# A change to a kernel

A Trainium2 kernel in raw Bass. Each change is traced through the code before it is run; then its result is given, and at the end why.

## The inputs

From the reference program:

~~~python
D_MODEL = 2048
BATCH = 1
SEQ = 256
DEPTH = 1
GRID_W = 64
NA_HEADS = 8
NA_HEAD_DIM = 128
NA_WIDTH = NA_HEADS * NA_HEAD_DIM
NA_MAX_ROWS = 8
NA_COLS = 16
S5_GROUP = 16
S5_GROUPS = 64
S5_WIDTH = S5_GROUP * S5_GROUPS
S5_STATE = 64
D_FF = 256 * (-(-8 * D_MODEL // (3 * 256)))
IN_COLS = 3 * NA_WIDTH + S5_WIDTH + 2 * D_MODEL
LN_EPS = 1e-5
DEEPNORM_ALPHA = (2.0 * DEPTH) ** 0.25
DEEPNORM_BETA = (8.0 * DEPTH) ** -0.25
kernel_name = "hybrid_natten_s5_gated_deepnorm"
_drawn_inputs = setup_inputs
def setup_inputs(seed: int = 0) -> dict:
    key = jax.random.key(seed)
    ks = jax.random.split(key, 32)
    f32 = jnp.float32
    L = DEPTH
    nrm = lambda k, shape, sc: jax.random.normal(k, shape, f32) * sc
    n = jnp.arange(S5_STATE, dtype=f32)
    return {
        "x": nrm(ks[0], (BATCH, SEQ, D_MODEL), 1.0),
        "w_in": nrm(ks[1], (L, D_MODEL, IN_COLS), D_MODEL ** -0.5),
        "b_gate": nrm(ks[2], (L, 2 * D_MODEL), 0.02),
        "na_rpb": nrm(ks[3], (L, NA_HEADS, 2 * NA_MAX_ROWS - 1, 2 * NA_COLS - 1), 0.1),
        "w_na_out": nrm(ks[4], (L, NA_WIDTH, D_MODEL), NA_WIDTH ** -0.5),
        "s5_a_re": -0.5 + nrm(ks[5], (L, 2, S5_GROUPS, S5_STATE), 0.01),
        "s5_a_im": math.pi * n + nrm(ks[6], (L, 2, S5_GROUPS, S5_STATE), 0.01),
        "s5_log_dt": jax.random.uniform(ks[7], (L, 2, S5_GROUPS), f32, math.log(1e-3), math.log(1e-1)),
        "s5_b_re": nrm(ks[8], (L, 2, S5_GROUPS, S5_STATE, S5_GROUP), (2 * S5_GROUP) ** -0.5),
        "s5_b_im": nrm(ks[9], (L, 2, S5_GROUPS, S5_STATE, S5_GROUP), (2 * S5_GROUP) ** -0.5),
        "s5_c_re": nrm(ks[10], (L, 2, S5_GROUPS, S5_GROUP, S5_STATE), (2 * S5_STATE) ** -0.5),
        "s5_c_im": nrm(ks[11], (L, 2, S5_GROUPS, S5_GROUP, S5_STATE), (2 * S5_STATE) ** -0.5),
        "s5_d": nrm(ks[12], (L, S5_GROUPS, S5_GROUP), 1.0),
        "w_glu": nrm(ks[13], (L, S5_WIDTH, S5_WIDTH), S5_WIDTH ** -0.5),
        "b_glu": nrm(ks[14], (L, S5_WIDTH), 0.02),
        "w_s5_out": nrm(ks[15], (L, S5_WIDTH, D_MODEL), S5_WIDTH ** -0.5),
        "w_out": nrm(ks[16], (L, D_MODEL, D_MODEL), DEEPNORM_BETA * D_MODEL ** -0.5),
        "ln1_g": 1.0 + nrm(ks[17], (L, D_MODEL), 0.02),
        "ln1_b": nrm(ks[18], (L, D_MODEL), 0.02),
        "w_ffn_gate": nrm(ks[19], (L, D_MODEL, D_FF), D_MODEL ** -0.5),
        "w_ffn_up": nrm(ks[20], (L, D_MODEL, D_FF), D_MODEL ** -0.5),
        "w_ffn_down": nrm(ks[21], (L, D_FF, D_MODEL), DEEPNORM_BETA * D_FF ** -0.5),
        "ln2_g": 1.0 + nrm(ks[22], (L, D_MODEL), 0.02),
        "ln2_b": nrm(ks[23], (L, D_MODEL), 0.02),
    }
def setup_inputs(seed=0):
    import zlib
    import numpy as np
    out = dict(_drawn_inputs(seed))
    spreads = {}
    factors = {'b_gate': 52.792,
     'na_rpb': 8.0,
     's5_a_re': 64.0,
     's5_a_im': 60.592,
     's5_log_dt': 62.0,
     's5_b_re': 64.0,
     's5_b_im': 64.0,
     's5_c_re': 64.0,
     's5_c_im': 64.0,
     'b_glu': 56.612,
     'ln1_g': 2.712,
     'ln1_b': 2.726,
     'ln2_g': 8.015,
     'ln2_b': 8.153}
    for name, (base, spread) in spreads.items():
        noise = np.random.default_rng([zlib.crc32(name.encode()), seed]).standard_normal(out[name].shape)
        drawn = base * np.exp(spread * noise) if base else spread * noise
        out[name] = __import__('jax').numpy.asarray(drawn.astype(out[name].dtype))
    for name, factor in factors.items():
        out[name] = (out[name] * factor).astype(out[name].dtype)
    return out
~~~

## The kernel

This version passes the check below. Parts that the changes do not touch are left out, as marked.

~~~python
from contextlib import ExitStack
import numpy as np
import concourse.bass as bass
from concourse import mybir
F32 = mybir.dt.float32
F32R = mybir.dt.float32r
I32 = mybir.dt.int32
ALU = mybir.AluOpType
ACT = mybir.ActivationFunctionType
AX = mybir.AxisListType
P = 128
T = 256
TT = T // P
D = 2048
KD = D // P
HEADS = 8
# ... lines 17 to 21 left out
NW = HEADS * DH
SW = 1024
KS = SW // P
# ... lines 25 to 27 left out
DFF = 5632
KF = DFF // P
EPS = 1e-5
ALPHA = 2.0 ** 0.25
# ... lines 32 to 37 stand in the diff
RAW = 4
SPL = 3
PER_F = 12
TILES = 8
# ... lines 42 to 45 left out
H_U = 0
H_V = H_U + 2 * KS
H_LOOP = H_V + 2 * KS
H_NA1 = H_LOOP + PER_F * HEADS
H_GLU = H_NA1 + 8
H_NA2 = H_GLU + 8
H_S5O = H_NA2 + 8
H_WO = H_S5O + KD
H_FF = H_WO + 4 * (KD // 2)
H_DN = H_FF + 4 * KF
H_END = H_DN + 4 * (KF // 2)
N_U, N_V, N_LOOP = 0, 8, 12
N_NA1 = N_LOOP + 6 * HEADS
N_GLU, N_NA2, N_S5O = N_NA1 + 8, N_NA1 + 16, N_NA1 + 24
N_WO = N_S5O + KD
N_FF = N_WO + 8
N_DN = N_FF + 2 * KF
U_ORDER = [(0, 0), (1, 0), (2, 0), (0, 1), (1, 1), (2, 1)] + [(n, h) for n in range(3, KS) for h in range(2)]
# ... lines 64 to 66 left out
U_EVAC = [i + LAG for i, (_, h) in enumerate(U_ORDER) if h == 1]
# ... lines 68 to 74 left out
def build(nc, wstream, xT, xtok, b_rows, c_rows, params, bias, cols, lnrows, out):
    ctx = ExitStack()
    with ctx:
        B0 = (nc.sbuf_base + 63) // 32 * 32
        def at(name, shape, dt, kb):
            return nc.alloc_sbuf_tensor_at(name, shape, dt, offset=B0 + int(kb * 1024))
        def sem(name):
            return ctx.enter_context(nc.semaphore(name))
        raw = at("raw", [P, RAW, HC], F32, 0)
        whi = at("whi", [P, SPL, HC], F32R, 16)
        wlo = at("wlo", [P, SPL, HC], F32R, 28)
        act16 = at("act16", [P, KD, 2, T], F32R, 40)
# ... lines 87 to 94 stand in the diff
        gs = at("gs", [P, KD, T], F32, 114)
        xraw = at("xraw", [P, KD, T], F32, 98)
        cm_all = at("cm_all", [P, KS, 3, TILES, 32], F32, 98)
        vout = at("vout", [P, TT, 512], F32, 122)
        ctmp = at("ctmp", [P, 2, 2 * TILES, 32], F32, 126)
        b_all = at("b_all", [P, KS, 512], F32, 74)
        b_lo_all = at("b_lo_all", [P, KS, 512], F32R, 74)
        b_hi_all = at("b_hi_all", [P, KS, 512], F32R, 133.75)
        u_all = at("u_all", [P, KS, 2, T], F32R, 149.75)
        c_all = at("c_all", [P, KS, 512], F32, 165.75)
        scratch = at("scratch", [P, 32, GROUPS], F32, 181.75)
        base_all = at("base_all", [P, GROUPS, BASE], F32, 190)
        base = at("base", [P, 2, TILES, BASE], F32, 130)
# ... lines 108 to 111 left out
        cmat = at("cmat", [P, 2, 3, TILES, 32], F32, 149.75)
        vcur = at("vcur", [P, 2, TT, DH], F32, 155.75)
        qk = at("qk", [P, 2, 2, T], F32, 157.75)
        bm = at("bm", [P, 2, TT, T], F32, 161.75)
        S = at("S", [P, TT, T], F32, 165.75)
        PT = at("PT", [P, TT, T], F32, 167.75)
        sm = at("sm", [P, 4, TT], F32, 169.75)
# ... lines 119 to 125 left out
        act8b = at("act8b", [P, KS, 2, T], F32R, 130)
        mid = at("mid", [P, KF, 2, T], F32R, 74)
        hp = at("hp", [P, TT, D], F32, 162)
        lnrow = at("lnrow", [P, 2, D], F32, 178)
# ... lines 130 to 135 left out
        b_dram = nc.dram_tensor("b_dram", [P, KS, 2, 512], F32, kind="Internal").ap()
        u_dram = nc.dram_tensor("u_dram", [P, KS, 2, T], F32, kind="Internal").ap()
        cm_dram = nc.dram_tensor("cm_dram", [P, KS, 3 * TILES * 32], F32, kind="Internal").ap()
        v_dram = nc.dram_tensor("v_dram", [T, NW], F32, kind="Internal").ap()
        raw_landed = [sem(f"raw_landed{i}") for i in range(RAW)]
        hi_ready, lo_ready, w_used = sem("hi_ready"), sem("lo_ready"), sem("w_used")
        uv_copied, loop_copied, res_added = sem("uv_copied"), sem("loop_copied"), sem("res_added")
        x_landed = [sem(f"x_landed{i}") for i in range(XP)]
        x_hi, x_lo = sem("x_hi"), sem("x_lo")
        col_landed, par_landed = sem("col_landed"), sem("par_landed")
        const_step = sem("const_step")
        par_step, par_done, tab_step, base_stored = sem("par_step"), sem("par_done"), sem("tab_step"), sem("base_stored")
        v_stored = [sem("v_stored0"), sem("v_stored1")]
        b_landed, b_hi, b_lo, b_stored = [sem(f"b_landed{i}") for i in range(4)], sem("b_hi"), sem("b_lo"), sem("b_stored")
        u_hi, u_lo, u_stored = sem("u_hi"), sem("u_lo"), sem("u_stored")
        c_landed, cm_step, cm_neg, cm_stored = [sem(f"c_landed{i}") for i in range(4)], sem("cm_step"), sem("cm_neg"), sem("cm_stored")
        cm_staged, u3_staged = [sem("cm_staged0"), sem("cm_staged1")], [sem("u3_staged0"), sem("u3_staged1")]
        u3_ready, b3_ready = sem("u3_ready"), sem("b3_ready")
        b3_staged = [sem("b3_staged_fwd"), sem("b3_staged_bwd")]
        base_staged = [sem("base_staged0"), sem("base_staged1")]
        v_staged = [sem("v_staged0"), sem("v_staged1")]
        bias_staged = [sem("bias_staged0"), sem("bias_staged1")]
        bu_ready, bu_read = sem("bu_ready"), sem("bu_read")
        w_turned, z_ready = sem("w_turned"), sem("z_ready")
        tab_prod, tab_half, tab_ready = sem("tab_prod"), sem("tab_half"), sem("tab_ready")
        prod_ready, y_done, fin_step = sem("prod_ready"), sem("y_done"), sem("fin_step")
        sc_ready, soft_step, exp_ready, sum_inv = sem("sc_ready"), sem("soft_step"), sem("exp_ready"), sem("sum_inv")
        p_ready, tr_ready, pt_ready, pv_done = sem("p_ready"), sem("tr_ready"), sem("pt_ready"), sem("pv_done")
        att_hi, att_lo = sem("att_hi"), sem("att_lo")
        gelu_done, ys_hi, ys_lo = sem("gelu_done"), sem("ys_hi"), sem("ys_lo")
        ga_sig, gs_sig, na_gated = sem("ga_sig"), sem("gs_sig"), sem("na_gated")
# ... lines 167 to 174 stand in the diff
        ln2_dve, ln2_pool, stored = sem("ln2_dve"), sem("ln2_pool"), sem("stored")
        block = ctx.enter_context(nc.Block())
        def bank_of(n):
            if n < N_V:
# ... lines 179 to 186 stand in the diff
                return (n - N_FF) % 6
            return (6 + n - N_DN) % 8
        def bank_before(n):
            return next((o for o in range(n - 1, -1, -1) if bank_of(o) == bank_of(n)), None)
        def taken(n):
            if n < N_LOOP:
                return uv_copied, n + 1
            if n < N_NA1:
                return loop_copied, n - N_LOOP + 1
            if n < N_GLU:
                return na_gated, n - N_NA1 + 1
# ... lines 198 to 209 left out
        def _(sp):
            def load(m, c):
                if not (isinstance(m, int) and 12 * m + c < RAW):
                    sp.wait_ge(lo_ready, 12 * m + (c - RAW + 1))
                sp.dma_start(raw[:, c % RAW, :], wstream[bass.ds(12 * m + c, 1), :, :].rearrange("o p n -> p (o n)")
                             ).then_inc(raw_landed[c % RAW], 16)
            def stage_u(f, p):
                for r, h in enumerate((0, 1, 0)):
                    sp.dma_start(u3_f32[32 * r:32 * r + 32, p, :, :], u_dram[:, bass.ds(f, 1), h, :]
                                 .rearrange("(q p) o n -> p q (o n)", p=32)).then_inc(u3_staged[p], 16)
            def stage(f, p):
                sp.dma_start(cmat[:, p, :, :, :].rearrange("p a b c -> p (a b c)"), cm_dram[:, bass.ds(f, 1), :]
                             .rearrange("p o n -> p (o n)")).then_inc(cm_staged[p], 16)
                sp.dma_start(bm[:, p, :, :], bias[bass.ds(f, 1), :, :].rearrange("o p (t n) -> p (o t) n", t=TT)
                             ).then_inc(bias_staged[p], 16)
                if not (isinstance(f, int) and f < 2):
                    sp.dma_start(base[:, p, :, :], base_dram[:, bass.ds(TILES * f, TILES), :]).then_inc(base_staged[p], 16)
                    sp.dma_start(vcur[:, p, :, :], v_dram[:, bass.ds(DH * f, DH)].rearrange("(t p) n -> p t n", p=P)
                                 ).then_inc(v_staged[p], 16)
            def stage_b(f, d):
                for r, h in enumerate((0, 0, 1)):
                    sp.dma_start(b3_f32[32 * r:32 * r + 32, d, :, :], b_dram[:, bass.ds(f, 1), h, 256 * d:256 * d + 256]
                                 .rearrange("(q p) o n -> p q (o n)", p=32)).then_inc(b3_staged[d], 16)
            for i in range(XP):
                sp.dma_start(xraw[:, 2 * i:2 * i + 2, :], xT[:, 2 * i:2 * i + 2, :]).then_inc(x_landed[i], 16)
                if i in X_TO_W:
                    load(0, X_TO_W[i])
            sp.dma_start(col[:, :], cols).then_inc(col_landed, 16)
            for c in range(RAW, H_LOOP):
                load(0, c)
                if c in (4, 6, 8, 10):
                    g = (c - 4) // 2
                    sp.dma_start(b_all[:, 2 * g:2 * g + 2, :], b_rows[:, 2 * g:2 * g + 2, :]).then_inc(b_landed[g], 16)
                if c in (12, 14, 16, 18):
                    g = (c - 12) // 2
                    sp.dma_start(c_all[:, 2 * g:2 * g + 2, :], c_rows[:, 2 * g:2 * g + 2, :]).then_inc(c_landed[g], 16)
                if c == 27:
                    sp.wait_ge(b_stored, 16 * KS)
                    sp.wait_ge(u_stored, 16 * KS)
# ... lines 249 to 252 left out
            def passes(k, last):
                for p in range(2):
                    for j in range(PER_F):
                        first = p == 0 and isinstance(k, int) and k == 0
                        if j == 3 and first:
                            sp.wait_ge(cm_stored, 16 * (KS // 2))
                            sp.wait_ge(base_stored, 16)
                            stage(0, 0)
                        if j == 2 and not first:
                            sp.wait_ge(bu_ready, TILES * (2 * k + p))
                            stage_b(2 * k + p, 1)
                        if j == 10 and not (p == 1 and last):
                            if not first:
                                sp.wait_ge(fin_step, 2 * (2 * k + p))
                                sp.wait_ge(att_lo, 2 * k + p)
                            stage_u(2 * k + p + 1, 1 - p)
                            stage(2 * k + p + 1, 1 - p)
                        if j == 11 and not (p == 1 and last):
                            sp.wait_ge(bu_ready, TILES * (2 * k + p) + 4)
# ... lines 272 to 274 left out
            with sp.Fori(1, HEADS // 2 - 1) as k:
                passes(k, False)
            passes(HEADS // 2 - 1, True)
# ... lines 278 to 286 stand in the diff
            n0 = (H_END - H_FF - 4) // 12
            c0 = H_FF + 4
            with sp.Fori(0, n0 // 2) as m:
                for c in range(c0, c0 + 12):
                    load(m, c)
            sp.wait_ge(h_step, 4)
            for r in range(2):
                sp.dma_start(lnrow[:, r, :], lnrows[2 + r:3 + r, :].to_broadcast([P, D])).then_inc(ln2_landed, 16)
            with sp.Fori(n0 // 2, n0) as m:
# ... lines 296 to 299 left out
            for i in LN2_STORES:
                if i in LN2_DVE:
                    sp.wait_ge(ln2_dve, LN2_DVE.index(i) + 1)
                else:
                    sp.wait_ge(ln2_pool, LN2_POOL.index(i) + 1)
                t, b = i // 4, slice(i % 4 * 512, i % 4 * 512 + 512)
                sp.dma_start(out[t * P:(t + 1) * P, b], hp[:, t, b]).then_inc(stored, 16)
            sp.wait_ge(stored, 16 * len(LN2_STORES))
        @block.gpsimd
        def _(pool):
            pool.memset(ident[:, :], 0.0).then_inc(const_step, 1)
            pool.memset(eps1[:, :], EPS).then_inc(const_step, 1)
# ... lines 312 to 314 left out
            pool.dma_start(scratch[:, 0:3, :], params).then_inc(par_landed, 16)
            for n in range(KS):
# ... lines 317 to 325 left out
            def tt(o, a, b, op):
                step(pool.tensor_tensor(o, a, b, op))
            q1 = [scratch[:, 22 + i, :].rearrange("p (g o) -> p g o", o=1) for i in range(2)]
            big = [scratch[:, 24 + 4 * i:28 + 4 * i, :].rearrange("p a b -> p (a b)") for i in range(2)]
            def cmul(ore, oim, are, aim, bre, bim, n):
                t1, t2 = (b[:, 0:GROUPS * min(n, 4)].rearrange("p (g n) -> p g n", n=min(n, 4)) for b in big)
                for s in range(0, n, 4):
                    e = min(n, s + 4)
                    sl = lambda a: a[:, :, s:e]
                    bb = [b.to_broadcast([P, GROUPS, e - s]) for b in (bre, bim)]
                    tt(t1, sl(are), bb[0], ALU.mult)
                    tt(t2, sl(aim), bb[1], ALU.mult)
                    tt(sl(ore), t1, t2, ALU.subtract)
                    tt(t1, sl(are), bb[1], ALU.mult)
                    tt(t2, sl(aim), bb[0], ALU.mult)
                    tt(sl(oim), t1, t2, ALU.add)
            def square():
                t1 = big[0][:, 0:GROUPS].rearrange("p (g o) -> p g o", o=1)
                t2 = big[1][:, 0:GROUPS].rearrange("p (g o) -> p g o", o=1)
                tt(t1, q1[1], q1[1], ALU.mult)
                tt(t2, q1[0], q1[1], ALU.mult)
                tt(t2, t2, t2, ALU.add)
                tt(q1[0], q1[0], q1[0], ALU.mult)
                tt(q1[0], q1[0], t1, ALU.subtract)
# ... lines 350 to 371 left out
            for f in range(2):
                step(pool.tensor_copy(base[:, f, :, :], base_all[:, TILES * f:TILES * f + TILES, :]))
            def table(f, p, i):
                s = TILES * f + i
                row = base[:, p, i, :]
                a = [row[:, O_A + AT * j:O_A + AT * j + 2 * AT].rearrange("p (c a o) -> p c a o", c=2, o=1)
                     .to_broadcast([P, 2, AT, BT]) for j in (1, 0)]
                for j in range(2):
                    b = row[:, O_B + BT * j:O_B + BT * j + BT].rearrange("p (c a b) -> p c a b", c=1, a=1)
                    pool.tensor_tensor(tt12[:, j, :, :].rearrange("p c (a b) -> p c a b", b=BT), a[j],
                                       b.to_broadcast([P, 2, AT, BT]), ALU.mult).then_inc(tab_prod, 1)
# ... lines 383 to 385 left out
            def products(f, p, i):
                s = TILES * f + i
# ... lines 388 to 393 left out
                for j in range(2):
                    pool.tensor_tensor(o[:, 2 * j:2 * j + 2, :], zc, e[:, j:j + 1, :].to_broadcast([P, 2, T]), ALU.mult
                                       ).then_inc(prod_ready, 1)
                pool.wait_ge(prod_ready, 2 * s + 2)
            def one_pass(k, p):
# ... lines 399 to 403 left out
                for i in range(TILES):
                    if i + 2 < TILES:
# ... lines 406 to 410 left out
            with pool.Fori(1, HEADS // 2) as k:
                one_pass(k, 0)
                one_pass(k, 1)
            pool.wait_ge(ln1_landed, 32)
            pool.wait_ge(hT_psum, 8)
            for t in range(TT):
                pool.tensor_tensor(hp[:, t, :], hp[:, t, :], lnrow[:, 0, :], ALU.mult).then_inc(h_step, 1)
                pool.wait_ge(h_step, 2 * t + 1)
                pool.tensor_tensor(hp[:, t, :], hp[:, t, :], lnrow[:, 1, :], ALU.add).then_inc(h_step, 1)
            pool.wait_ge(ln2_landed, 32)
            for n, i in enumerate(LN2_POOL):
                v, b = hp[:, i // 4, i % 4 * 512:i % 4 * 512 + 512], slice(i % 4 * 512, i % 4 * 512 + 512)
                pool.wait_ge(ln2_norm, n + 1)
                pool.tensor_tensor(v, v, lnrow[:, 0, b], ALU.mult).then_inc(ln2_mul, 1)
                pool.wait_ge(ln2_mul, n + 1)
                pool.tensor_tensor(v, v, lnrow[:, 1, b], ALU.add).then_inc(ln2_pool, 1)
        @block.scalar
        def _(act):
# ... lines 429 to 433 left out
            def store_v(b):
                act.wait_ge(uv_copied, KS + 2 * b + 2)
# ... lines 436 to 442 left out
            for c in range(3, H_LOOP):
                split_hi(0, c)
                if 0 <= c - 7 < KS:
                    act.wait_ge(b_landed[(c - 7) // 2], 16)
                    act.activation(b_hi_all[:, c - 7, :], b_all[:, c - 7, :], ACT.Copy).then_inc(b_hi, 1)
                if c in (11, 13, 15, 17):
                    g = (c - 11) // 2
                    act.wait_ge(b_lo, 2 * g + 2)
# ... lines 451 to 462 stand in the diff
                    g = (c - 18) // 3
                    act.wait_ge(cm_step, 6 * g + 3)
                    act.activation(cm_all[:, 2 * g:2 * g + 2, 2, :, :], cm_all[:, 2 * g:2 * g + 2, 0, :, :], ACT.Copy,
# ... lines 466 to 473 left out
                if c == H_V + 12:
# ... lines 475 to 487 left out
            def table_rev(k, p, i):
                s = TILES * (2 * k + p) + i
# ... lines 490 to 492 left out
            def softmax_norm(k, p):
                f = 2 * k + p
                act.wait_ge(sum_inv, f + 1)
                for t in range(TT):
                    act.activation(S[:, t, :], S[:, t, :], ACT.Copy, scale=sm[:, 3, t:t + 1]).then_inc(p_ready, 1)
            def softmax_exp(k, p):
                f = 2 * k + p
                act.wait_ge(soft_step, 3 * f + 3)
                for t in range(TT):
                    act.activation(S[:, t, :], S[:, t, :], ACT.Exp, bias=sm[:, 1, t:t + 1],
                                   accum_out=sm[:, 2, t:t + 1]).then_inc(exp_ready, 1)
            def pt_copy(f):
# ... lines 505 to 507 left out
                act.activation(PT[:, :, :].rearrange("p t n -> p (t n)"), ps[TB][:, :], ACT.Copy).then_inc(pt_ready, 1)
# ... lines 509 to 524 left out
            def one_pass(k, p, first, last=False):
                c0 = H_LOOP + PER_F * p
                for j in range(PER_F):
# ... lines 528 to 539 left out
                    if j >= 1 + LAG and (j - 1 - LAG) % 2 == 0:
                        loop_copy(k, p, (j - 1 - LAG) // 2)
# ... lines 542 to 553 left out
                    for i in range(TILES):
                        if BU_SLOT[i] + LAG - 1 == j:
                            table_rev(k, p, i)
            act.wait_ge(u_stored, 16 * KS)
            one_pass(0, 0, True)
            one_pass(0, 1, False)
            with act.Fori(1, HEADS // 2 - 1) as k:
                one_pass(k, 0, False)
                one_pass(k, 1, False)
            one_pass(HEADS // 2 - 1, 0, False)
            one_pass(HEADS // 2 - 1, 1, False, last=True)
            act.wait_ge(col_landed, 16)
            loop_copy(HEADS // 2 - 1, 1, 5)
            for j in range(8):
                split_hi(0, H_NA1 + j)
                if j == 0:
                    attn_hi(HEADS - 1)
                if j == 5:
                    act.wait_ge(fin_step, 2 * KS)
                    uf = u[:, :, :]
# ... lines 574 to 581 stand in the diff
                act.wait_ge(w_used, H_GLU + t + 1)
                if t >= 4:
                    act.wait_ge(glu_y, t - 3)
                act.activation(ev2[:, t % 4, :], ps[bank_of(N_GLU + t)][:, 0:T], ACT.Sigmoid, bias=col[:, 32 + t:33 + t]
                               ).then_inc(glu_sig, 1)
# ... lines 587 to 589 left out
            def mix_split(t):
                act.wait_ge(mix_ready, t + 1)
                act.activation(act16[:, t, 0, :], ga[:, t, :], ACT.Copy).then_inc(mix_hi, 1)
            for j in range(8):
# ... lines 594 to 605 stand in the diff
                    glu_split(2 * (j - 3))
                    glu_split(2 * (j - 3) + 1)
                for t in (2 * j, 2 * j + 1):
# ... lines 609 to 621 stand in the diff
                act.activation(lnm[:, :, 4:5], lnm[:, :, 1:2], ACT.Sqrt, bias=eps1[:, :]).then_inc(sd_ready, 1)
            def mid_split_hi(n, b):
                act.wait_ge(mid_ready, n + 1)
# ... lines 625 to 673 left out
            act.wait_ge(ln_step, 4)
            for i in LN2_POOL:
                t = i // 4
                v = hp[:, t, i % 4 * 512:i % 4 * 512 + 512]
                act.activation(v, v, ACT.Identity, scale=lnm[:, t, 2:3], bias=lnm[:, t, 3:4]).then_inc(ln2_norm, 1)
        @block.vector
        def _(dve):
# ... lines 681 to 691 left out
            (ARE, AIM, DT, X, Y, NI, RR, EM, EX, H1, H2, SH, CH, CY, SY, KR, KI, T0, T1, T2, P0, P1) = (
                scratch[:, i, :] for i in range(22))
            def ts(o, a, s1, s2, *ops):
                step(dve.tensor_scalar(o, a, s1, s2, *ops))
            def tt(o, a, b, op):
# ... lines 697 to 708 stand in the diff
                stt(P0, P0, 1.0, RR, ALU.add, ALU.mult)
                ts(T1.bitcast(I32), NI, 127.0, 8388608.0, ALU.add, ALU.mult)
                if o_em is not None:
                    ts(T2, T1, -1.0, None, ALU.add)
# ... lines 713 to 724 stand in the diff
                for c in TWO_PI:
                    stt(Y, NI, -c, Y, ALU.mult, ALU.add)
                ts(H1, Y, 0.5, None, ALU.mult)
                tt(H2, H1, H1, ALU.mult)
                ts(P0, H2, SIN_C[-1], None, ALU.mult)
                for c in SIN_C[-2::-1]:
                    stt(P0, P0, c, H2, ALU.add, ALU.mult)
                stt(SH, P0, 1.0, H1, ALU.add, ALU.mult)
            def cosines():
                ts(P0, H2, COS_C[-1], None, ALU.mult)
                for c in COS_C[-2::-1]:
                    stt(P0, P0, c, H2, ALU.add, ALU.mult)
                ts(CH, P0, 1.0, None, ALU.add)
                stt(SY, SH, 2.0, CH, ALU.mult, ALU.mult)
                stt(P1, SH, -2.0, SH, ALU.mult, ALU.mult)
                ts(CY, P1, 1.0, None, ALU.add)
            def gains():
                tt(H1, EM, CY, ALU.mult)
                tt(H1, H1, P1, ALU.add)
                tt(H2, EX, SY, ALU.mult)
                tt(T0, ARE, ARE, ALU.mult)
                tt(T1, AIM, AIM, ALU.mult)
                tt(T2, T0, T1, ALU.add)
                step(dve.reciprocal(T2, T2))
                tt(T0, H1, ARE, ALU.mult)
                tt(T1, H2, AIM, ALU.mult)
                tt(T0, T0, T1, ALU.add)
                tt(KR, T0, T2, ALU.mult)
                tt(T0, H2, ARE, ALU.mult)
                tt(T1, H1, AIM, ALU.mult)
                tt(T0, T0, T1, ALU.subtract)
                tt(KI, T0, T2, ALU.mult)
            def first_entries():
                def put(o, src):
                    step(dve.tensor_copy(base_all[:, :, o], src))
                put(O_R, EX)
                put(O_KR, KR)
                put(O_KI, KI)
                step(dve.tensor_scalar(base_all[:, :, O_NKI], KI, -1.0, None, ALU.mult))
                step(dve.memset(base_all[:, :, O_B], 1.0))
                step(dve.memset(base_all[:, :, O_B + BT], 0.0))
                put(O_B + 1, CY)
                put(O_B + BT + 1, SY)
                put(O_A + AT, CH)
                dve.tensor_copy(base_all[:, :, O_A + 2 * AT], SH).then_inc(par_done, 1)
            def u_low(t):
                dve.wait_ge(u_hi, t + 1)
                low(u_all[:, t, 1, :], u[:, t, :], u_all[:, t, 0, :], u_lo)
            c4 = c_all[:, :, :].rearrange("p f (i r n) -> p (f i) r n", i=TILES, r=2)
            def c_product(n):
                g, o = divmod(n, 6)
                t = slice(2 * TILES * g, 2 * TILES * g + 2 * TILES)
                cr, ci = c4[:, t, 0, :], c4[:, t, 1, :]
                kr, ki = (v[:, t].rearrange("p (i o) -> p i o", o=1).to_broadcast([P, 2 * TILES, 32]) for v in (KR, KI))
# ... lines 779 to 789 left out
                elif o == 1:
                    i = dve.tensor_tensor(t2, ci, ki, ALU.mult)
                elif o == 2:
                    i = dve.tensor_tensor(cm_all[:, 2 * g:2 * g + 2, 0, :, :], f1, f2, ALU.subtract)
                elif o == 3:
                    i = dve.tensor_tensor(t1, cr, ki, ALU.mult)
                elif o == 4:
                    i = dve.tensor_tensor(t2, ci, kr, ALU.mult)
                else:
# ... lines 799 to 805 stand in the diff
                if i in X_TO_W and X_TO_W[i] < 3:
# ... lines 807 to 814 stand in the diff
                if j in U_EVAC:
# ... lines 816 to 829 stand in the diff
                if j == 8 + LAG:
                    dve.wait_ge(w_used, H_V + 8)
                    for t in range(TT):
                        dve.tensor_copy(vout[:, t, :], ps[bank_of(N_V + t)][:, :]).then_inc(uv_copied, 1)
            def v_last():
                dve.wait_ge(w_used, H_V + 16)
                dve.wait_ge(v_stored[0], 16)
                for t in range(TT):
                    dve.tensor_copy(vout[:, t, :], ps[bank_of(N_V + 2 + t)][:, :]).then_inc(uv_copied, 1)
            def turn(k, p, i):
                s = TILES * (2 * k + p) + i
# ... lines 841 to 843 left out
                for j in range(2):
                    dve.tensor_tensor(m12[:, j, :, :], bu, E[:, i % 4, j:j + 1, :].to_broadcast([P, 2, T]), ALU.mult
                                      ).then_inc(bu_read, 1)
                dve.wait_ge(bu_read, 2 * s + 2)
# ... lines 848 to 854 left out
                r = base[:, p, i, O_R:O_R + 1].to_broadcast([P, T])
# ... lines 856 to 867 left out
            def softmax_max(k, p):
# ... lines 869 to 873 left out
                dve.scalar_tensor_tensor(out=S[:, :, :], in0=ps[AB][:, :].rearrange("p (t n) -> p t n", t=TT), scalar=SCALE,
                                         in1=bm[:, p, :, :], op0=ALU.mult, op1=ALU.add).then_inc(soft_step, 1)
                dve.wait_ge(soft_step, 3 * f + 1)
                dve.tensor_reduce(sm[:, 0, :], S[:, :, :], AX.X, ALU.max).then_inc(soft_step, 1)
# ... lines 878 to 888 left out
            def one_pass(k, p, first):
                c0 = H_LOOP + PER_F * p
                for j in range(PER_F):
# ... lines 892 to 902 left out
                    for i in range(TILES):
                        if BU_SLOT[i] + LAG == j:
# ... lines 905 to 907 left out
            with dve.Fori(1, HEADS // 2) as k:
                one_pass(k, 0, False)
                one_pass(k, 1, False)
            def na_gate(t, h):
                dve.wait_ge(w_used, h + 1)
                dve.wait_ge(ga_sig, t + 1)
                dve.tensor_tensor(ga[:, t, :], ps[bank_of(N_NA1 + t if t < 8 else N_NA2 + t - 8)][:, 0:T], ga[:, t, :],
                                  ALU.mult).then_inc(na_gated, 1)
            for j in range(8):
                split_lo(0, H_NA1 + j)
                if j == 0:
                    attn_low(HEADS - 1)
                if j == 4:
                    finish(HEADS - 1, 1)
# ... lines 922 to 949 stand in the diff
                dve.wait_ge(gs_sig, t + 1)
                dve.tensor_tensor(gs[:, t, :], ps[bank_of(N_S5O + t)][:, 0:T], gs[:, t, :], ALU.mult).then_inc(so_gated, 1)
                dve.wait_ge(so_gated, t + 1)
                dve.tensor_tensor(ga[:, t, :], gs[:, t, :], ga[:, t, :], ALU.add).then_inc(mix_ready, 1)
            def mix_low(t):
                dve.wait_ge(mix_hi, t + 1)
# ... lines 956 to 965 stand in the diff
                dve.scalar_tensor_tensor(out=v, in0=v, scalar=ALPHA, in1=ps[bank_of(n)][:, :], op0=ALU.mult, op1=ALU.add
                                         ).then_inc(res_added, 1)
                dve.wait_ge(*taken(n))
                dve.bn_stats(stats[:, t, b, :], v).then_inc(stat_ready, 1)
            def centre(i):
                t, b = i // 4, slice(i % 4 * 512, i % 4 * 512 + 512)
                dve.scalar_tensor_tensor(out=hp[:, t, b], in0=hp[:, t, b], scalar=lnm[:, t, 0:1], in1=lnrow[:, 0, b],
                                         op0=ALU.subtract, op1=ALU.mult).then_inc(ln2_gain, 1)
            def moments(e, between=None):
                dve.wait_ge(stat_ready, 8 * (e + 1))
                for t in range(TT):
                    dve.bn_aggr(lnm[:, t, 0:2], stats[:, t, :, :].rearrange("p a b -> p (a b)")).then_inc(var_ready, 1)
                dve.wait_ge(var_ready, TT * (e + 1))
                if between:
                    between()
                dve.wait_ge(sd_ready, e + 1)
                dve.reciprocal(lnm[:, :, 2:3], lnm[:, :, 4:5]).then_inc(ln_step, 1)
                dve.wait_ge(ln_step, 2 * e + 1)
                dve.scalar_tensor_tensor(out=lnm[:, :, 3:4], in0=lnm[:, :, 0:1], scalar=-1.0, in1=lnm[:, :, 2:3],
                                         op0=ALU.mult, op1=ALU.mult).then_inc(ln_step, 1)
# ... lines 986 to 997 stand in the diff
                        residual(N_WO + 2 * b + t, H_WO + 8 * b + 7, t, b)
            for c in range(3):
                split_lo(0, H_FF + c)
            for t in range(TT):
                residual(N_WO + 6 + t, H_WO + 31, t, 3)
            moments(0)
            for b in range(4):
                for t in range(TT):
                    v = hp[:, t, b * 512:(b + 1) * 512]
                    dve.tensor_scalar(v, v, lnm[:, t, 2:3], lnm[:, t, 3:4], ALU.mult, ALU.add).then_inc(norm_ready, 1)
# ... lines 1008 to 1040 left out
            def dn_evac(b):
                for t in range(TT):
# ... lines 1043 to 1055 left out
            for n, i in enumerate(LN2_DVE):
                if n > 0:
                    centre(i)
                t, b = i // 4, slice(i % 4 * 512, i % 4 * 512 + 512)
                dve.wait_ge(ln2_gain, n + 1)
                dve.scalar_tensor_tensor(out=hp[:, t, b], in0=hp[:, t, b], scalar=lnm[:, t, 2:3], in1=lnrow[:, 1, b],
                                         op0=ALU.mult, op1=ALU.add).then_inc(ln2_dve, 1)
        @block.tensor
        def _(pe):
# ... lines 1065 to 1076 left out
            def prod_b(c, act, k0, banks, start, stop):
                s = c % SPL
                for i in range(2):
                    hi, lo = (w[:, s, i * 512:(i + 1) * 512] for w in (whi, wlo))
                    for t in range(TT):
# ... lines 1082 to 1100 left out
            for j in range(16):
# ... lines 1102 to 1105 left out
                wait_split(0, H_V + j)
                prod_b(H_V + j, act16, 2 * (j % 8), [ps[bank_of(n)], ps[bank_of(n + 1)]], j % 8 == 0, j % 8 == 7)
            def s5_in(k, p, i):
                f = 2 * k + p
                s = TILES * f + i
# ... lines 1111 to 1115 left out
                if not (isinstance(s, int) and s < 2):
                    pe.wait_ge(bu_read, 2 * s - 2)
# ... lines 1118 to 1134 left out
            def scores(k, p):
# ... lines 1136 to 1139 left out
                for t in range(TT):
# ... lines 1141 to 1143 left out
            def transposes(k, p):
# ... lines 1145 to 1148 left out
                else:
                    pe.wait_ge(pt_ready, f)
                for b in range(TT):
                    for t in range(TT):
                        mm = pe.transpose(ps[TB][:, (b * TT + t) * P:(b * TT + t + 1) * P], S[:, t, b * P:(b + 1) * P],
                                          ident[:, :])
                mm.then_inc(tr_ready, 1)
            def attend(f, k, p):
                pe.wait_ge(pt_ready, f + 1)
                pe.wait_ge(v_staged[p], 16 * k + 16)
                for b in range(TT):
                    mm = pe.matmul(ps[AB][:, 0:T], vcur[:, p, b, :], PT[:, b, :], start=b == 0, stop=b == TT - 1)
# ... lines 1161 to 1163 left out
            def one_pass(k, p, first):
                for j in range(PER_F):
# ... lines 1166 to 1173 left out
                    wait_split(2 * k, c)
                    prod_a(2 * k, c, act16, 8 * (j % 2), 8, ps[bank_of(n)], j % 2 == 0, j % 2 == 1)
                    if not first:
# ... lines 1177 to 1190 stand in the diff
            one_pass(0, 0, True)
            one_pass(0, 1, False)
            with pe.Fori(1, HEADS // 2) as k:
                one_pass(k, 0, False)
                one_pass(k, 1, False)
            def last_head(kt):
                if kt == HEADS - 1:
                    pe.wait_ge(att_lo, HEADS)
            for j in range(24):
# ... lines 1200 to 1205 stand in the diff
                       last_head if j == 0 else None)
                if j == 2:
                    s5_out(HEADS - 1, HEADS // 2 - 1, 1, 1)
            for j in range(KD):
                wait_bank(N_S5O + j)
                wait_split(0, H_S5O + j)
                if j == 0:
                    pe.wait_ge(glu_lo, KS)
                prod_a(0, H_S5O + j, act8b, 0, 8, ps[bank_of(N_S5O + j)], True, True)
# ... lines 1215 to 1223 left out
            def h_rows(g):
                pe.wait_ge(norm_ready, 2 * (g // 2) + 2)
# ... lines 1226 to 1229 left out
                for e in range(2):
                    for t in range(TT):
                        mm = pe.transpose(ps[4 + g % 4][:, e * T + t * P:e * T + (t + 1) * P],
                                          hp[:, t, (2 * g + e) * P:(2 * g + e + 1) * P], ident[:, :])
# ... lines 1234 to 1268 left out
def kernel(**inputs):
# ... lines 1270 to 1279 left out
    q, k, v, u, g1, g2 = np.split(w, [NW, 2 * NW, 3 * NW, 3 * NW + SW, 3 * NW + SW + D], axis=1)
# ... lines 1281 to 1290 left out
    xT = x.T.reshape(KD, P, T).transpose(1, 0, 2)
    def states(m):
        return m.reshape(2, KS, 4, 2, NS).transpose(3, 4, 1, 0, 2).reshape(P, GROUPS)
# ... lines 1294 to 1316 left out
    lnrows = np.stack([a["ln1_g"][0], a["ln1_b"][0], a["ln2_g"][0], a["ln2_b"][0]])
# ... lines 1318 to 1326 left out
~~~

## The check

Each version is built for the chip and then run in the instruction-level simulator with its race detector on. The run must end, and the outputs must be finite and agree with the reference within bounds. A version can fail by a data race, a semaphore race, a deadlock, NaN or inf, wrong values, a read of memory that it has not written, or a refusal by the build. The simulator fills memory that was never written with NaN and refuses most reads of bytes that still belong to an earlier tile.

## Change 1, to the kernel above

~~~diff
--- before.py
+++ after.py
@@ -32,6 +32,7 @@
 SCALE = DH ** -0.5
 X_TO_W = {0: 0, 3: 1, 5: 2, 7: 3}
 Y_SLOT = 7
+LAG_P = 3
 LAG = 2
 XP = 8
 HC = 1024
@@ -87,8 +88,8 @@
         ident = at("ident", [P, P], F32, 72)
         col = at("col", [P, 80], F32, 72.75)
         stats = at("stats", [P, TT, 4, 6], F32, 73.125)
-        lnm = at("lnm", [P, TT, 5], F32, 73.375)
-        eps1 = at("eps1", [P, 1], F32, 73.5)
+        lnm = at("lnm", [P, TT, 6], F32, 73.375)
+        eps1 = at("eps1", [P, 1], F32, 73.75)
         act8a = at("act8a", [P, KS, 2, T], F32R, 74)
         u = at("u", [P, KS, T], F32, 90)
         ga = at("ga", [P, KD, T], F32, 98)
@@ -167,8 +168,8 @@
         glu_sig, glu_y, glu_hi, glu_lo = (sem(n) for n in ("glu_sig", "glu_y", "glu_hi", "glu_lo"))
         so_gated, mix_ready, mix_hi, mix_lo = sem("so_gated"), sem("mix_ready"), sem("mix_hi"), sem("mix_lo")
         xtok_landed, ln1_landed, ln2_landed = sem("xtok_landed"), sem("ln1_landed"), sem("ln2_landed")
-        stat_ready, var_ready, sd_ready, ln_step, norm_ready = (
-            sem(n) for n in ("stat_ready", "var_ready", "sd_ready", "ln_step", "norm_ready"))
+        stat_ready, sqrt_loaded, var_ready, sd_ready, ln_step, norm_ready = (
+            sem(n) for n in ("stat_ready", "sqrt_loaded", "var_ready", "sd_ready", "ln_step", "norm_ready"))
         hT_psum, hT_f32, hT_hi, hT_lo, h_step = (sem(n) for n in ("hT_psum", "hT_f32", "hT_hi", "hT_lo", "h_step"))
         g_silu, mid_ready, mid_hi, mid_lo = (sem(n) for n in ("g_silu", "mid_ready", "mid_hi", "mid_lo"))
         ln2_norm, ln2_gain, ln2_mul = sem("ln2_norm"), sem("ln2_gain"), sem("ln2_mul")
@@ -179,8 +180,10 @@
                 return n
             if n < N_LOOP:
                 return (5, 6, 7, 2)[n - N_V]
+            if n < N_NA1:
+                return n % 3
             if n < N_WO:
-                return n % 3
+                return (0, 1, 2, 3, 4, 7)[(n - N_NA1) % 6]
             if n < N_FF:
                 return (3 + n - N_WO) % 8
             if n < N_DN:
@@ -278,9 +281,12 @@
             for c in range(H_NA1, H_S5O + KD):
                 if c == H_S5O:
                     sp.wait_ge(ys_lo, 1)
-                    sp.dma_start(hp[:, :, :], xtok.rearrange("(t p) n -> p t n", p=P)).then_inc(xtok_landed, 16)
-                    for r in range(2):
-                        sp.dma_start(lnrow[:, r, :], lnrows[r:r + 1, :].to_broadcast([P, D])).then_inc(ln1_landed, 16)
+                if c in (H_S5O, H_S5O + 2, H_S5O + 4, H_S5O + 6):
+                    b = slice(256 * (c - H_S5O), 256 * (c - H_S5O) + 512)
+                    sp.dma_start(hp[:, :, b], xtok[:, b].rearrange("(t p) n -> p t n", p=P)).then_inc(xtok_landed, 16)
+                if c in (H_S5O + 8, H_S5O + 11):
+                    n = (c - H_S5O - 8) // 3
+                    sp.dma_start(lnrow[:, n, :], lnrows[n:n + 1, :].to_broadcast([P, D])).then_inc(ln1_landed, 16)
                 load(0, c)
             for c in range(H_WO, H_FF + 4):
                 load(0, c)
@@ -451,12 +457,12 @@
                     for h, v in enumerate((b_hi_all, b_lo_all)):
                         act.dma_start(b_dram[:, 2 * g:2 * g + 2, h, :], v[:, 2 * g:2 * g + 2, :].bitcast(F32)
                                       ).then_inc(b_stored, 16)
-                if c - 1 in U_EVAC:
-                    t = U_EVAC.index(c - 1)
+                if c - 2 in U_EVAC:
+                    t = U_EVAC.index(c - 2)
                     act.wait_ge(uv_copied, t + 1)
                     act.activation(u_all[:, t, 0, :], u[:, t, :], ACT.Copy).then_inc(u_hi, 1)
-                if c - 3 in U_EVAC:
-                    t = U_EVAC.index(c - 3)
+                if c - 4 in U_EVAC:
+                    t = U_EVAC.index(c - 4)
                     act.wait_ge(u_lo, t + 1)
                     act.dma_start(u_dram[:, t, :, :], u_all[:, t, :, :].bitcast(F32)).then_inc(u_stored, 16)
                 if c in (18, 21, 24, 27):
@@ -574,8 +580,8 @@
                     act.activation(uf, uf, ACT.Gelu_apprx_tanh).then_inc(gelu_done, 1)
                     act.wait_ge(gelu_done, 1)
                     act.activation(act8b[:, :, 0, :], uf, ACT.Copy).then_inc(ys_hi, 1)
-                if j >= 4:
-                    for t in (2 * (j - 4), 2 * (j - 4) + 1):
+                if j < 4:
+                    for t in (2 * j, 2 * j + 1):
                         g = ga[:, t, :]
                         act.activation(g, g, ACT.Sigmoid, bias=col[:, t:t + 1]).then_inc(ga_sig, 1)
             def glu_act(t):
@@ -594,12 +600,12 @@
                 split_hi(0, H_GLU + j)
                 t = 8 + j
                 act.activation(ga[:, t, :], ga[:, t, :], ACT.Sigmoid, bias=col[:, t:t + 1]).then_inc(ga_sig, 1)
-                if j >= LAG:
-                    glu_act(j - LAG)
+                if j >= LAG_P:
+                    glu_act(j - LAG_P)
             for j in range(8):
                 split_hi(0, H_NA2 + j)
-                if j < LAG:
-                    glu_act(8 - LAG + j)
+                if j < LAG_P:
+                    glu_act(8 - LAG_P + j)
                 if j == 3:
                     act.wait_ge(w_used, H_NA2)
                 if 3 <= j < 7:
@@ -609,13 +615,16 @@
                     act.activation(gs[:, t, :], gs[:, t, :], ACT.Sigmoid, bias=col[:, 16 + t:17 + t]).then_inc(gs_sig, 1)
             for j in range(KD):
                 split_hi(0, H_S5O + j)
-                if j >= LAG + 1:
-                    mix_split(j - LAG - 1)
+                if j >= LAG_P + 1:
+                    mix_split(j - LAG_P - 1)
             for j in range(32):
                 split_hi(0, H_WO + j)
-                if j < LAG + 1:
-                    mix_split(KD - LAG - 1 + j)
+                if j < LAG_P + 1:
+                    mix_split(KD - LAG_P - 1 + j)
             def sd(e):
+                if e > 0:
+                    act.wait_ge(sqrt_loaded, e)
+                act.activation(lnm[:, 0, 5:6], eps1[:, :], ACT.Sqrt).then_inc(sqrt_loaded, 1)
                 act.wait_ge(var_ready, 2 * e + 2)
                 if e > 0:
                     act.wait_ge(ln_step, 2 * e)
@@ -697,12 +706,13 @@
                 step(dve.tensor_tensor(o, a, b, op))
             def stt(o, a, s, b, op0, op1):
                 step(dve.scalar_tensor_tensor(out=o, in0=a, scalar=s, in1=b, op0=op0, op1=op1))
-            def expm1(o_em, o_ex, v):
+            def reduce_exp(v):
                 ts(T0, v, -87.0, 88.5, ALU.max, ALU.min)
                 ts(NI, T0, 1.4426950408889634, MAGIC, ALU.mult, ALU.add)
                 ts(NI, NI, MAGIC, None, ALU.subtract)
                 stt(RR, NI, -LN2_HI, T0, ALU.mult, ALU.add)
                 stt(RR, NI, -LN2_LO, RR, ALU.mult, ALU.add)
+            def expm1(o_em, o_ex):
                 ts(P0, RR, EXP_C[-1], None, ALU.mult)
                 for c in EXP_C[-2::-1]:
                     stt(P0, P0, c, RR, ALU.add, ALU.mult)
@@ -713,12 +723,18 @@
                     tt(o_em, P0, T1, ALU.mult)
                     tt(o_em, o_em, T2, ALU.add)
                 stt(o_ex, P0, 1.0, T1, ALU.add, ALU.mult)
-            def time_steps():
-                expm1(None, DT, DT)
-            def decays():
-                tt(X, ARE, DT, ALU.mult)
-                tt(Y, AIM, DT, ALU.mult)
-                expm1(EM, EX, X)
+            def time_steps(part):
+                if part == 0:
+                    reduce_exp(DT)
+                else:
+                    expm1(None, DT)
+            def decays(part):
+                if part == 0:
+                    tt(X, ARE, DT, ALU.mult)
+                    tt(Y, AIM, DT, ALU.mult)
+                    reduce_exp(X)
+                else:
+                    expm1(EM, EX)
             def sines():
                 ts(NI, Y, 1.0 / (2 * np.pi), MAGIC, ALU.mult, ALU.add)
                 ts(NI, NI, MAGIC, None, ALU.subtract)
@@ -799,7 +815,23 @@
                     i = dve.scalar_tensor_tensor(out=cm_all[:, 2 * g:2 * g + 2, 1, :, :], in0=f1, scalar=-1.0, in1=f2,
                                                  op0=ALU.mult, op1=ALU.subtract)
                 i.then_inc(cm_step, 1)
-            parts = {3: time_steps, 5: decays, 7: sines, 9: cosines, 11: gains, 13: first_entries}
+            def parameters(j):
+                if j == 3:
+                    time_steps(0)
+                elif j == 4:
+                    time_steps(1)
+                elif j == 6:
+                    decays(0)
+                elif j == 7:
+                    decays(1)
+                elif j == 9:
+                    sines()
+                elif j == 11:
+                    cosines()
+                elif j == 13:
+                    gains()
+                elif j == 14:
+                    first_entries()
             for i in range(XP):
                 dve.wait_ge(x_hi, i + 1)
                 low(act16[:, 2 * i:2 * i + 2, 1, :], xraw[:, 2 * i:2 * i + 2, :], act16[:, 2 * i:2 * i + 2, 0, :], x_lo)
@@ -807,8 +839,8 @@
                     split_lo(0, X_TO_W[i])
             for j in range(3, H_V + LAG):
                 split_lo(0, j)
-                if j - 2 in U_EVAC:
-                    u_low(U_EVAC.index(j - 2))
+                if j - 3 in U_EVAC:
+                    u_low(U_EVAC.index(j - 3))
                 if j >= 16:
                     c_product(2 * (j - 16))
                     c_product(2 * (j - 16) + 1)
@@ -816,14 +848,13 @@
                     t = U_EVAC.index(j)
                     dve.wait_ge(w_used, j - LAG + 1)
                     dve.tensor_copy(u[:, t, :], ps[bank_of(N_U + t)][:, 0:T]).then_inc(uv_copied, 1)
-                if j in parts:
-                    if j == 3:
-                        dve.wait_ge(par_landed, 16)
-                    parts[j]()
+                if j == 3:
+                    dve.wait_ge(par_landed, 16)
+                parameters(j)
             for j in range(LAG, 16):
                 split_lo(0, H_V + j)
-                if H_V + j - 2 in U_EVAC:
-                    u_low(U_EVAC.index(H_V + j - 2))
+                if H_V + j - 3 in U_EVAC:
+                    u_low(U_EVAC.index(H_V + j - 3))
                 if j < 12:
                     c_product(2 * j)
                     c_product(2 * j + 1)
@@ -922,28 +953,28 @@
                 if j == 6:
                     dve.wait_ge(ys_hi, 1)
                     low(act8b[:, :, 1, :], u[:, :, :], act8b[:, :, 0, :], ys_lo)
-                if j >= LAG:
-                    na_gate(j - LAG, H_NA1 + j - LAG)
+                if j >= LAG_P:
+                    na_gate(j - LAG_P, H_NA1 + j - LAG_P)
             def glu_mult(t):
                 dve.wait_ge(glu_sig, t + 1)
                 dve.tensor_tensor(u[:, t, :], u[:, t, :], ev2[:, t % 4, :], ALU.mult).then_inc(glu_y, 1)
             for j in range(8):
                 split_lo(0, H_GLU + j)
-                if j < LAG:
-                    na_gate(8 - LAG + j, H_GLU - LAG + j)
-                if j >= LAG + 1:
-                    glu_mult(j - LAG - 1)
+                if j < LAG_P:
+                    na_gate(8 - LAG_P + j, H_GLU - LAG_P + j)
+                if j >= LAG_P + 1:
+                    glu_mult(j - LAG_P - 1)
             for j in range(8):
                 split_lo(0, H_NA2 + j)
-                if j >= LAG:
-                    na_gate(8 + j - LAG, H_NA2 + j - LAG)
-                if j < LAG + 1:
-                    glu_mult(8 - LAG - 1 + j)
+                if j >= LAG_P:
+                    na_gate(8 + j - LAG_P, H_NA2 + j - LAG_P)
+                if j < LAG_P + 1:
+                    glu_mult(8 - LAG_P - 1 + j)
                 if j >= 4:
                     for t in (2 * (j - 4), 2 * (j - 4) + 1):
                         dve.wait_ge(glu_hi, t + 1)
                         low(act8b[:, t, 1, :], u[:, t, :], act8b[:, t, 0, :], glu_lo)
-            for t in range(16 - LAG, 16):
+            for t in range(16 - LAG_P, 16):
                 na_gate(t, H_NA2 + t - 8)
             def s5o_evac(t):
                 dve.wait_ge(w_used, H_S5O + t + 1)
@@ -956,10 +987,10 @@
                 low(act16[:, t, 1, :], ga[:, t, :], act16[:, t, 0, :], mix_lo)
             for j in range(KD):
                 split_lo(0, H_S5O + j)
-                if j >= LAG:
-                    s5o_evac(j - LAG)
-                if j >= LAG + 2:
-                    mix_low(j - LAG - 2)
+                if j >= LAG_P:
+                    s5o_evac(j - LAG_P)
+                if j >= LAG_P + 2:
+                    mix_low(j - LAG_P - 2)
             def residual(n, h, t, b):
                 dve.wait_ge(w_used, h + 1)
                 v = hp[:, t, b * 512:(b + 1) * 512]
@@ -986,12 +1017,12 @@
                 dve.wait_ge(ln_step, 2 * e + 2)
             for j in range(32):
                 split_lo(0, H_WO + j)
-                if j < LAG:
-                    s5o_evac(KD - LAG + j)
-                if j < LAG + 2:
-                    mix_low(KD - LAG - 2 + j)
+                if j < LAG_P:
+                    s5o_evac(KD - LAG_P + j)
+                if j < LAG_P + 2:
+                    mix_low(KD - LAG_P - 2 + j)
                 if j == 4:
-                    dve.wait_ge(xtok_landed, 16)
+                    dve.wait_ge(xtok_landed, 64)
                 if j % 8 == 1 and j > 8:
                     for t in range(TT):
                         b = j // 8 - 1
@@ -1177,14 +1208,14 @@
                         f1, k1, p1 = before(k, p)
                         if j == 0:
                             s5_out(f1, k1, p1, 1)
-                    if j == 5:
+                    if j == 4:
                         scores(k, p)
                     if j == Y_SLOT:
                         s5_out(2 * k + p, k, p, 0)
                     for i in range(TILES):
                         if BU_SLOT[i] == j:
                             s5_in(k, p, i)
-                    if j == 9:
+                    if j == 8:
                         transposes(k, p)
                     if j == 11:
                         attend(2 * k + p, k, p)
@@ -1200,6 +1231,10 @@
                 h, n = H_NA1 + j, N_NA1 + j
                 if j == 8:
                     pe.wait_ge(ys_lo, 1)
+                if j == 3:
+                    pe.wait_ge(bu_read, 2 * TILES * KS)
+                if j == 5:
+                    pe.wait_ge(pt_ready, HEADS)
                 wait_bank(n)
                 wait_split(0, h)
                 prod_a(0, h, act8b if 8 <= j < 16 else act8a, 0, 8, ps[bank_of(n)], True, True,
~~~

### Trace

1. The hunks, in diff order.
 - `LAG_P = 3` is added beside `LAG = 2`.
 - `lnm` grows to 6 columns; `eps1` moves to 73.75 KiB.
 - Semaphore `sqrt_loaded` is added.
 - `bank_of` keeps `n % 3` for the loop and uses (0,1,2,3,4,7) from N_NA1 to N_WO.
 - SP splits the xtok load into four and spaces out the `lnrow` loads.
 - ACT's u high split moves to `c - 2`, its u store to `c - 4`.
 - The first eight `ga` sigmoids move to NA1 j = 0..3.
 - GLU and mix work on ACT takes LAG_P.
 - `sd` gains a small Sqrt into `lnm[:, 0, 5:6]`.
 - DVE's parameter work is split in halves and rescheduled; `u_low` moves to `j - 3`.
 - DVE's gates, GLU multiply, S5O evacuation and mix low take LAG_P; the xtok wait becomes 64.
 - PE moves `scores` to j = 4 and `transposes` to j = 8, and waits on `bu_read` and `pt_ready` at tail j = 3 and 5.

2. Space. `lnm` takes 48 bytes from 73.375, ending near 73.422. `eps1` takes 4 bytes at 73.75, below `act8a` at 74. `stats` takes 192 bytes and ends at 73.3125. No overlap.

3. Does the new Sqrt read an unwritten `eps1`, or race? The Pool memset precedes all Pool table and product work, on which ACT's loop depends through waits long before `sd(0)`. The write is column 5 of row 0. DVE touches columns 0..3 and reads column 4, and the real Sqrt writes column 4. The second write of column 5 waits `sqrt_loaded >= 1`. The bytes are disjoint.

4. Banks. N_LOOP = 12, N_NA1 = 60, N_GLU = 68, N_NA2 = 76, N_S5O = 84, N_WO = 100. n = 60..65 take 0,1,2,3,4,7. For n = 63 `bank_before` gives 3, an old U product, so it cannot see loop users of that bank; the question is who guards them. The PE adds `bu_read >= 2*TILES*KS` = 128 at j = 3 and `pt_ready >= 8` at j = 5. Every tile gives two `bu_read` increments, so 128 means all 64 tiles are read. `pt_ready` 8 means the last `pt_copy` has read `ps[TB]`. These match a layout with the BU pair on 3 and 4 and TB on 7; the constants are in left-out lines. The last AB reader is covered by `last_head`, `att_lo >= 8`, at j = 0. The tail `s5_out` at j = 2 needs a bank outside 3, 4 and 7; its constant is left out too.

5. Bank reuse in the tail. n reuses the bank of n - 6. `na_gate(t)` runs at DVE j = t + 3, three chunks before the reuse. n = 99 has index 39 % 6 = 3, bank 3, and n = 100 also has bank 3. WO chunk 0 therefore needs `s5o_evac(15)`, which is at WO j = 2 behind `split_lo(H_WO + 2)`. With SPL = 3 that split needs chunk H_WO - 1 used, which is the last S5O chunk. It does not need WO chunk 0, so no cycle.

6. LAG_P coverage. NA1 j = 3..7 gives t 0..4, GLU j = 0..2 gives 5..7. NA2 j = 3..7 gives 8..12, and `range(13, 16)` the rest. `glu_act` runs 0..4, then 5..7. `glu_mult` runs 0..3 at GLU j = 4..7, then 4..7 at NA2 j = 0..3. `ev2` slot 3 for t = 7 needs `glu_y` 4, given at GLU j = 7. `glu_split(0)` on ACT at NA2 j = 3 needs only `glu_y` 1, and DVE's `low` starts at j = 4. S5O evacuates 0..12 then 13..15; `mix_split` does 0..11 then 12..15; `mix_low` does 0..10 then 11..15. Complete, with no cycle.

7. Do the moved `ga` sigmoids read finished gates? t = 0..7 come from early heads. By the tail, PE's waits on `loop_copied` for bank reuse and ACT's `w_used` waits order them. `col_landed` is waited before the tail.

8. The xtok DMAs. Columns start at 0, 512, 1024, 1536 with 512 each; 4 * 16 = 64, and the consumer waits for the full 64. `lnrow` rows 0 and 1 load at c = +8 and +11, total 32. `ys_lo` is waited before the first. One item moved: the first hp DMA follows the load needing `lo_ready` H_NA2 + 4, i.e. `split_lo(NA2 + 3)`, while `glu_mult(7)` now comes after that split. It would collide only if `ev2` lies in hp's 162..178 KiB; its address is left out. `u` at 90 is clear.

9. u split. U_EVAC is 5,6,7,9,11,13,15,17. ACT high runs at c = 7..19, DVE low at 8..20, store at 9..21. DVE's second loop starts at H_V + 2 = 18 and so reaches 20. SP's `u_stored` wait at c = 27 can be met.

10. Parameters. `reduce_exp` leaves NI and RR for the next chunk's `expm1`; nothing printed between writes them. X and Y are made at j = 6, sines at 9, cosines at 11, gains at 13, first entries at 14. `c_product` first uses KR and KI at 16. P1, H2 and SH survive from their producers.

11. `scores` at PE j = 4. q and k products end at chunks 1 and 3. ACT copies the second at its j = 5, since `(5 - 3) // 2` = 1. `split_hi` for chunk 5 needs the slot of chunk 2, already used, so the PE waiting after chunk 4 blocks nothing here. `transposes` at j = 8 comes after chunk 8 and that slot's `s5_in`. ACT and DVE can split through chunk 11 with chunk 8 used, provided the softmax slots in left-out lines do not depend on later PE work. No printed cycle.

12. Weighing. No printed line yields a fault. The riskiest new access is the tail's write to banks 3, 4 and 7, closed by `pe.wait_ge(bu_read, 2 * TILES * KS)` and `pe.wait_ge(pt_ready, HEADS)`. What remains rests on the address of `ev2`, the loop bank constants and the softmax slots. The forecast is that it passes.

Verdict before the run: it passes the check (chance of passing: 77 in 100).

### Result

The version passed the check.

## Why change 1 passed

A near version deadlocked:

~~~text
DeadlockException: Deadlock detected!
simulate(): machine quiescent with 13 timeline(s) still parked — deadlock:
  Core 0: DVE waits for an instruction of its own.
  The program has branches, so an instruction said to be still to come may never run.
  Core 0: DVE is stuck at I-4803 (TensorTensor, kernel.py:984): so_gated (Sem190) is 14 and must be >= 15. DVE I-4810 (TensorTensor, kernel.py:982) would add 1, but comes 4 instructions after this wait, on the same engine.
  Core 0: ACT is stuck at I-2945 (Activation, kernel.py:598): mix_ready (Sem191) is 13 and must be >= 14. DVE I-4803 (TensorTensor, kernel.py:984) would add 1, but DVE is stuck at it; 1 more instruction would add to it.
[cut]
~~~

From that version to this one:

~~~diff
--- before.py
+++ after.py
@@ -1018,8 +1018,8 @@
             for j in range(32):
                 split_lo(0, H_WO + j)
-                if j < LAG:
-                    s5o_evac(KD - LAG + j)
-                if j < LAG + 2:
-                    mix_low(KD - LAG - 2 + j)
+                if j < LAG_P:
+                    s5o_evac(KD - LAG_P + j)
+                if j < LAG_P + 2:
+                    mix_low(KD - LAG_P - 2 + j)
                 if j == 4:
                     dve.wait_ge(xtok_landed, 64)
~~~

LAG_P stretches the skewed chains in the tail that use it, and each of these chains is cut in two: one loop stops short and the next loop makes up the rest. Both halves must use the same lag.

In the S5O loop `if j >= LAG_P:` runs `s5o_evac` for t = 0..12, and `if j >= LAG_P + 2:` runs `mix_low` for 0..10. In the passing version `s5o_evac(KD - LAG_P + j)` then gives 13, 14, 15 and `mix_low(KD - LAG_P - 2 + j)` gives 11..15, so nothing is missing.

The near version kept LAG in the second half only. `s5o_evac(KD - LAG + j)` starts at 14, so 13 is never run. `so_gated` gains one per call and reaches 14 after the multiply of call 14, but that call waits `so_gated, t + 1` = 15. The message says exactly this: DVE stuck at 14 needing 15, the next increment 4 instructions later on the same engine. ACT is held behind it: `mix_ready` is 13, from t = 0..12, and `mix_split(13)` needs 14. `mix_low` would also have skipped 11, which that run did not reach.

The rule comes from the code and the message: the waits count calls by index, so a skipped index starves an engine that waits on that count by index, here its own.

The trace in hindsight. The forecast was right. Step 6 decided it: it counts "S5O evacuates 0..12 then 13..15" and "`mix_low` does 0..10 then 11..15", which is just what the near version breaks. Steps 4, 8 and 11 rested in part on left-out lines, as they say: the banks of the BU pair, of TB and of the tail `s5_out`, the address of `ev2`, the softmax slots. Step 7 also leans on unprinted writers of `ga`, and step 6 on the unprinted body of `glu_split`, without saying so. The pass settles these for the simulator: no race or deadlock was reported there. The chip was not run.

To carry over. When the lag of a software-skewed chain changes, list the indices produced by the main loop and by the loop that drains it, and check that together they cover each index once and in order, since waits such as `so_gated, t + 1` count calls.
